# Gated layer of chunked RWKV recurrence, strided attention and squared-ReLU feed-forward

A Trainium2 kernel in Tile, and a series of changes to it. Each change is traced through the code, then its result is given.

The kernel normalises the input and projects it through weights split into high and low `F32R` parts, which a ring of DMA loads feeds. It then runs a three-group attention, a 16-chunk RWKV recurrence, gates, an output projection and a squared-ReLU feed-forward. `Project` stores per-chunk operands in DRAM tiles (`AR_d`, `AK_d`, `TB_d`, `BKT_d`), `Inverse.unit` inverts the 64 by 64 blocks in `TB_d`, and `Chain` loads them chunk by chunk, carrying the state in rows of `SV`. `weave` interleaves Python generators by a modelled clock, and this sets the order in which instructions are written. PE and Pool keep that order under `manual_schedule`, the other engines may be reordered by Tile, and Tile adds the waits for data and for tile slots.

## The kernel

This version passes the check below. Parts that the changes do not touch are left out, as marked.

~~~python
from contextlib import ExitStack
import numpy as np
import concourse.bass as bass
import concourse.tile as tile
from concourse import mybir
from concourse.masks import make_identity
F32 = mybir.dt.float32
F32R = mybir.dt.float32r
AF = mybir.ActivationFunctionType
ALU = mybir.AluOpType
AX = mybir.AxisListType
PSUM = bass.MemoryType.PSUM
DRAM = bass.MemoryType.DRAM
S = 1024
D = 1024
NH = 16
C = 64
NM = 8
DECAY_C = float(np.exp(np.float64(-0.5)))
RWKV0 = 2304
GATE0 = 2304 + 3328
NEG = -1.0e30
DVE_LAG = 1.2
GROUPS = ((1, 8), (4, 2), (16, 1))
# ... lines 25 to 27 left out
def split_hi_lo(nc, raw, hi, lo):
    nc.scalar.copy(hi, raw)
    nc.vector.tensor_sub(lo, raw, hi)
class Side:
    def __init__(self, gen, share=None):
        self.gen, self.share, self.ready, self.spent = gen, share, 0.0, 0.0
    def step(self, t):
        x = next(self.gen, None)
        if x is None:
            self.gen = None
# ... lines 38 to 41 left out
        return t + cost
def weave(g, main, *sides, rest=()):
    spent = 0.0
    for s in sides:
        s.spent = 0.0
    for cost in main:
        g.clock += cost
        spent += cost
        for s in sides + rest:
            while s.gen is not None and s.ready <= g.clock and (s.share is None or s.spent < s.share * spent):
                g.clock = s.step(g.clock)
    while True:
        left = [s for s in sides if s.gen is not None]
        if not left:
            break
        s = min(left, key=lambda s: s.ready)
        g.clock = s.step(max(g.clock, s.ready))
def seq(*gens):
    for x in gens:
        yield from x
def constants(g, ins):
    nc, cp = g.nc, g.const
    g.ident = cp.tile([128, 128], F32, name="ident")
    make_identity(nc, g.ident)
    vrow = cp.tile([128, 128], F32, name="vrow")
    nc.sync.dma_start(vrow[0:V_N, :], ins["vecs"])
    with g.tc.tile_pool(name="ps_c", bufs=1, space=PSUM, reuse_waits="tile") as pp:
        pv = pp.tile([128, 512], F32, name="pv")
        nc.tensor.transpose(pv[:, 0:V_N], vrow[0:V_N, :], g.ident[0:V_N, 0:V_N])
        g.vec = cp.tile([128, V_N], F32, name="vec")
        nc.vector.tensor_copy(g.vec, pv[:, 0:V_N])
    v = g.vec
    g.omu = cp.tile([128, 26], F32, name="omu")
    nc.vector.tensor_scalar(g.omu, v[:, V_MU:V_MU + 26], -1.0, 1.0, op0=ALU.mult, op1=ALU.add)
    g.hw0 = cp.tile([128, 16], F32, name="hw0")
    nc.vector.tensor_scalar(g.hw0, v[:, V_W0:V_W0 + 16], 0.5, None, op0=ALU.mult)
    g.nkk = cp.tile([128, 8], F32, name="nkk")
    nc.vector.tensor_scalar(g.nkk, v[:, V_KK:V_KK + 8], -1.0, None, op0=ALU.mult)
    g.ka2 = cp.tile([128, 8], F32, name="ka2")
    nc.vector.tensor_scalar(g.ka2, v[:, V_KA:V_KA + 8], 0.5, None, op0=ALU.mult)
    g.ka1 = cp.tile([128, 8], F32, name="ka1")
    nc.vector.tensor_scalar(g.ka1, v[:, V_KA:V_KA + 8], -0.5, 1.0, op0=ALU.mult, op1=ALU.add)
    g.blk1 = cp.tile([128, 2], F32, name="blk1")
# ... lines 85 to 87 left out
    g.blkr = cp.tile([128, 8, 2], F32, name="blkr")
    nc.vector.tensor_mul(g.blkr, v[:, V_RK:V_RK + 8].unsqueeze(2).to_broadcast([128, 8, 2]),
                         g.blk1.unsqueeze(1).to_broadcast([128, 8, 2]))
    g.nhalf = cp.tile([128, 16], F32, name="nhalf")
    nc.vector.memset(g.nhalf, -0.5)
def inv_rms(g, src, sm, junk):
    nc = g.nc
    ms = sm.tile([128, 1], F32, name="ms")
    nc.scalar.activation(junk, src, AF.Square, accum_out=ms)
    mv = sm.tile([128, 1], F32, name="mv")
    nc.vector.tensor_scalar(mv, ms, 1.0 / D, 1.0e-6, op0=ALU.mult, op1=ALU.add)
    rs = sm.tile([128, 1], F32, name="rs")
    nc.gpsimd.tensor_tensor(rs, mv, g.nhalf[:, 0:1], ALU.pow)
    return rs
def rows_to_fm(g, j, xt, hi, lo, gain0, sm, ps, wk):
    nc = g.nc
    sq = wk.tile([128, 1024], F32, name="sq")
    rs = inv_rms(g, xt, sm, sq)
    xn = wk.tile([128, 1024], F32, name="xn")
    nc.vector.tensor_scalar(xn, xt, rs, None, op0=ALU.mult)
    for q in range(2):
        pt = ps.tile([128, 512], F32, name="pt")
# ... lines 110 to 114 left out
        yv = wk.tile([128, 4, 128], F32, name="yv")
# ... lines 116 to 119 left out
class Weights:
    def __init__(self, g, c, raw=3, split=2):
        self.g = g
        self.rawp = c.enter_context(g.tc.tile_pool(name="wraw", bufs=raw, reuse_waits="tile"))
        self.spl = c.enter_context(g.tc.tile_pool(name="wspl", bufs=split, reuse_waits="tile"))
        self.queue, self.raws, self.parts = [], [], []
        self.ahead = raw - 1
    def push(self, src, pool=None):
        self.queue.append((src, pool))
    def _load(self):
        src, pool = self.queue.pop(0)
        kt, n = src.shape[0] // 128, src.shape[1]
        raw = self.rawp.tile([128, kt, n], F32, name="raw", tag="raw")
        self.g.nc.sync.dma_start(raw, src.rearrange("(k p) n -> p k n", p=128))
        self.raws.append((raw, pool))
    def _split(self):
        raw, pool = self.raws.pop(0)
        pool = self.spl if pool is None else pool
        hi = pool.tile(list(raw.shape), F32R, name="whi", tag="whi")
        lo = pool.tile(list(raw.shape), F32R, name="wlo", tag="wlo")
        split_hi_lo(self.g.nc, raw, hi, lo)
        self.parts.append((hi, lo))
    def fill(self, split=1):
        while self.queue and len(self.raws) < self.ahead + (0 if self.parts else 1):
            self._load()
        while self.raws and len(self.parts) < split:
            self._split()
            if self.queue:
                self._load()
    def next(self, ahead=1):
        self.fill(1)
        part = self.parts.pop(0)
        self.fill(ahead)
        return part
HALF = (slice(0, 512), slice(512, 1024))
# ... lines 155 to 165 left out
def dense_fm(g, ps, part, xhi, xlo, use, halves=(0, 1), pd=None):
    if pd is None:
        pd = ps.tile([128, 1024], F32, name="pd")
# ... lines 169 to 175 left out
def input_norm(g, ins, hhi, hlo):
    nc, tc = g.nc, g.tc
    with ExitStack() as c:
        xp = c.enter_context(tc.tile_pool(name="in_x", bufs=8, reuse_waits="tile"))
        wk = c.enter_context(tc.tile_pool(name="in_wk", bufs=2, reuse_waits="tile"))
        sm = c.enter_context(tc.tile_pool(name="in_sm", bufs=8, reuse_waits="tile"))
        ps = c.enter_context(tc.tile_pool(name="in_ps", bufs=4, space=PSUM, reuse_waits="tile"))
        xts = []
        for j in range(8):
            xt = xp.tile([128, 1024], F32, name="xt")
            nc.sync.dma_start(xt, ins["x"][j * 128:(j + 1) * 128, :])
            xts.append(xt)
        for h in range(2):
            for j in range(4 * h, 4 * h + 4):
                sq = wk.tile([128, 1024], F32, name="sq")
                rs = inv_rms(g, xts[j], sm, sq)
                nc.vector.tensor_scalar(xts[j], xts[j], rs, None, op0=ALU.mult)
            for k in range(8):
                pt = ps.tile([128, 512], F32, name="pt")
# ... lines 195 to 199 left out
class Project:
    def __init__(self, g, ins, W, ps, hhi, hlo, c):
        self.g, self.ins, self.W, self.ps, self.hhi, self.hlo = g, ins, W, ps, hhi, hlo
        nc, tc = g.nc, g.tc
        self.fp = c.enter_context(tc.tile_pool(name="fp", bufs=2, reuse_waits="tile"))
        self.tp = tp = c.enter_context(tc.tile_pool(name="tp", bufs=1, reuse_waits="tile"))
        self.ps1 = c.enter_context(tc.tile_pool(name="ps_e", bufs=1, space=PSUM, reuse_waits="tile"))
        self.ps2 = c.enter_context(tc.tile_pool(name="ps_f", bufs=3, space=PSUM, reuse_waits="tile"))
        self.side = (slice(0, 64), slice(64, 128))
        self.w2a2 = tp.tile([128, 1024], F32, name="w2a2")
        nc.sync.dma_start(self.w2a2[0:64, :], ins["w_w2"])
        nc.sync.dma_start(self.w2a2[64:128, :], ins["w_a2"])
        rmask = tp.tile([128, 4, 64], F32, name="rmask")
        nc.gpsimd.memset(rmask, 1.0)
        nc.gpsimd.memset(rmask[:, :, 0:1], 0.0)
        self.rmask = rmask.rearrange("p c t -> p (c t)")
        self.mask = mask = tp.tile([128, 128], F32, name="mask")
        nc.gpsimd.memset(mask, 1.0)
        for r0 in (0, 64):
            for c0, base in ((0, -1), (64, 0)):
                blk = mask[r0:r0 + 64, c0:c0 + 64]
                nc.gpsimd.affine_select(blk, blk, pattern=[[1, 64]], compare_op=ALU.is_ge, fill=0.0, base=base,
                                        channel_multiplier=-1)
        self.G = tp.tile([128, 16, 65], F32, name="G")
        nc.gpsimd.memset(self.G[:, :, 0:1], 1.0)
        self.xw = tp.tile([128, 1024], F32, name="xw")
        self.done = {}
        cols = lambda b0: ins["w_in"][:, RWKV0 + b0:RWKV0 + b0 + 128]
        W.push(cols(3072))
        W.push(cols(3200))
        for m in range(NM):
            for i in (1, 0, 2):
                W.push(cols(i * 1024 + m * 128))
    def shift(self, pd, f, col):
        g, nc = self.g, self.g.nc
        t1 = self.tp.tile([128, 1024], F32, name="t1")
# ... lines 236 to 239 left out
    def lora(self):
        g, nc = self.g, self.g.nc
        pw, pg = self.W.next(2), self.W.next()
        pds = [self.ps.tile([128, 1024], F32, name="pd") for _ in range(2)]
        def use_g(pd):
            f = self.fp.tile([128, 1024], F32, name="f")
            self.shift(pd, f, 25)
            nc.scalar.activation(g.sfg, f, AF.Sigmoid)
        def use_w(pd):
            f = self.fp.tile([128, 1024], F32, name="f")
# ... lines 250 to 255 left out
    def decay(self, m):
# ... lines 257 to 259 left out
        G = self.G
        sg = tp.tile([128, 1024], F32, name="Gi")
        for hs in HALF:
            pu = self.ps1.tile([128, 512], F32, name="pu")
# ... lines 264 to 267 left out
        L = tp.tile([128, 1024], F32, name="L")
# ... lines 269 to 272 left out
        Gi = tp.tile([128, 1024], F32, name="Gi")
        nc.scalar.activation(Gi, L, AF.Exp, scale=DECAY_C)
        nc.gpsimd.tensor_copy(g.GC[:, m, :], G[:, :, 64])
        a = tp.tile([128, 1024], F32, name="a")
        for hs in HALF:
            pa = self.ps1.tile([128, 512], F32, name="pu")
# ... lines 279 to 281 left out
        q = self.fp.tile([128, 1024], F32, name="q")
# ... lines 283 to 285 left out
    def project(self, m):
        g, nc, tp, fp, side = self.g, self.g.nc, self.tp, self.fp, self.side
        c3 = lambda t: t.rearrange("p (c t) -> p c t", t=64)
        G = self.G
        AR = fp.tile([128, 16, 128], F32, name="AR")
        BK = fp.tile([128, 16, 128], F32, name="BK")
        sq = fp.tile([128, 1024], F32, name="sqk")
        kkc = g.vec[:, V_KK + m:V_KK + m + 1]
        out = {}
        def use_k(pd):
            Gi, a, q = self.prep
            fk = fp.tile([128, 1024], F32, name="f")
            self.shift(pd, fk, 8 + m)
            nc.scalar.activation(sq, fk, AF.Square, scale=kkc)
            nc.vector.scalar_tensor_tensor(AR[:, :, 0:64], c3(fk), g.nkk[:, m:m + 1], G[:, :, 0:64], op0=ALU.mult, op1=ALU.mult)
            nc.vector.scalar_tensor_tensor(a, fk, kkc, a, op0=ALU.mult, op1=ALU.mult)
            nc.vector.tensor_mul(q, q, fk)
            for hp in range(2):
                r = side[hp]
                nc.vector.tensor_mul(BK[r, :, side[hp]], c3(a)[r], c3(Gi)[r])
                nc.vector.tensor_mul(BK[r, :, side[1 - hp]], c3(q)[r], c3(Gi)[r])
        def use_r(pd):
            Gi, a, q = self.prep
            fr = fp.tile([128, 1024], F32, name="f")
            self.shift(pd, fr, m)
            nc.vector.tensor_mul(AR[:, :, 64:128], c3(fr), G[:, :, 1:65])
            nc.gpsimd.dma_start(g.AR_d[:, :, m, :], AR)
            nc.vector.scalar_tensor_tensor(q, q, g.vec[:, V_RK + m:V_RK + m + 1], fr, op0=ALU.mult, op1=ALU.mult)
            out["q"] = q
        def use_v(pd):
            fv = fp.tile([128, 1024], F32, name="f")
            self.shift(pd, fv, 16 + m)
            self.done[m] = (AR, BK, sq, out["q"], fv)
        for use in (use_k, use_r, use_v):
            yield from dense_fm(g, self.ps, self.W.next(), self.hhi, self.hlo, use)
    def finish(self, m):
# ... lines 322 to 324 left out
        VT = tp.tile([128, 8, 128], F32, name="VT")
        for h in range(2):
            pt = ps2.tile([128, 512], F32, name="pm")
            for i in range(4):
                J = h * 4 + i
# ... lines 330 to 333 left out
        s2 = tp.tile([128, 8, 2], F32, name="s2")
        for src, dst in ((sq, s2), (q, g.BON[:, :, 2 * m:2 * m + 2])):
            for h in range(2):
                pt = ps2.tile([128, 512], F32, name="pm")
                for i in range(4):
                    J = h * 4 + i
                    nc.tensor.transpose(pt[:, i * 128:(i + 1) * 128], src[:, J * 128:(J + 1) * 128], g.ident)
                nc.vector.tensor_reduce(dst[:, 4 * h:4 * h + 4, :], pt.rearrange("p (j h i) -> p j h i", h=2, i=64), axis=AX.X, op=ALU.add)
                yield 430.0
        nc.vector.tensor_scalar(s2, s2, 1.0e-24, None, op0=ALU.max)
        for e in range(2):
            for hp in range(2):
                nc.vector.reciprocal(g.INV2[side[hp], m, e::2], s2[side[e], :, hp])
        for b in range(4):
            csl = slice(4 * b, 4 * b + 4)
            AKs = fp.tile([128, 4, 128], F32, name="AKs")
            Bs = fp.tile([128, 4, 128], F32, name="Bs")
            BKs = fp.tile([128, 4, 128], F32, name="BKs")
            for hp in range(2):
                pt = ps2.tile([128, 512], F32, name="pm")
                for i in range(4):
                    cc = 4 * b + i
                    nc.tensor.matmul(pt[:, i * 128:(i + 1) * 128], BK[side[hp], cc, :], AR[side[hp], cc, :], start=True, stop=True)
                p3 = pt.rearrange("p (c t) -> p c t", c=4)
                for rows, dst in ((side[1 - hp], AKs), (side[hp], Bs)):
                    nc.vector.tensor_mul(dst[rows], p3[rows], mask[rows].unsqueeze(1).to_broadcast([64, 4, 128]))
                yield 860.0
            nc.gpsimd.dma_start(g.AK_d[:, csl, m, :], AKs)
            nc.gpsimd.dma_start(g.TB_d[:, csl, m, :], Bs)
            for hp in range(2):
                pt = ps2.tile([128, 512], F32, name="pm")
                for i in range(4):
                    cc = 4 * b + i
                    nc.tensor.transpose(pt[:, i * 64:(i + 1) * 64], BK[side[hp], cc, :], g.ident[side[hp], side[hp]])
                nc.scalar.copy(BKs[:, :, side[hp]], pt[:, 0:256].rearrange("p (c j) -> p c j", c=4))
                yield 220.0
            nc.scalar.dma_start(g.BKT_d[:, csl, m, :], BKs)
class Inverse:
    def __init__(self, g, c, ps):
        self.g, self.ps = g, ps
        self.one = c.enter_context(g.tc.tile_pool(name="inv1", bufs=1, reuse_waits="tile"))
    def unit(self, u):
        g, nc, one = self.g, self.g.nc, self.one
        Bt = self.one.tile([128, 32, 64], F32, name="Bt")
        for i in range(2):
            nc.sync.dma_start(Bt[:, i * 16:(i + 1) * 16, :], g.TB_d[:, :, 2 * u + i, 0:64])
        E = one.tile([128, 32, 32], F32, name="E")
        X = one.tile([128, 32, 32], F32, name="X")
        iT = one.tile([128, 32], F32, name="iT")
# ... lines 383 to 385 left out
        for hp, b, r in quads:
            nc.vector.transpose(E[r], Bt[r, :, 32 * b:32 * b + 32].rearrange("p m t -> p t m"))
            yield 0.0, DVE_LAG * 1140.0
        nc.vector.tensor_mul(E, E, iT.unsqueeze(2).to_broadcast([128, 32, 32]))
        nc.scalar.copy(X, E)
        yield 0.0, DVE_LAG * 1140.0
        tmp = one.tile([128, 256], F32, name="tmp")
        for s in range(1, 31):
            n = 31 - s
            tv = tmp[:, 0:n * s].rearrange("p (t k) -> p t k", k=s)
            nc.vector.tensor_mul(tv, E[:, s + 1:32, s:s + 1].to_broadcast([128, n, s]), X[:, s:s + 1, 0:s].to_broadcast([128, n, s]))
            nc.vector.tensor_add(X[:, s + 1:32, 0:s], X[:, s + 1:32, 0:s], tv)
            yield 0.0, DVE_LAG * 2 * (n * s + 70.0)
        nc.vector.memset(X.rearrange("p t s -> p (t s)")[:, ::33], 1.0)
        for hp, b, r in quads:
            if b == 0:
                nc.vector.transpose(E[r].rearrange("p m s -> p s m"), X[r].rearrange("p t s -> p s t"))
                yield 0.0, DVE_LAG * 1140.0
        half = [(slice(hp * 64, hp * 64 + 32), slice(hp * 64 + 32, hp * 64 + 64)) for hp in range(2)]
        for q in range(2):
            qs = slice(q * 16, (q + 1) * 16)
            pt = self.ps.tile([128, 512], F32, name="psc", bufs=2)
            for i in range(16):
                for r0, r1 in half:
                    nc.tensor.matmul(pt[r1, i * 32:(i + 1) * 32], Bt[r0, q * 16 + i, 32:64], E[r0, q * 16 + i, :], start=True, stop=True)
            for r0, r1 in half:
                nc.vector.tensor_mul(E[r1, qs, :], pt[r1, :].rearrange("p (m s) -> p m s", m=16),
                                     inv[r1, qs].unsqueeze(2).to_broadcast([32, 16, 32]))
            yield 0.0, DVE_LAG * 1140.0
        for hp, b, r in quads:
            nc.vector.transpose(Bt[r, :, 32 * b:32 * b + 32].rearrange("p m t -> p t m"), X[r])
            yield 0.0, DVE_LAG * 1140.0
        for q in range(2):
            qs = slice(q * 16, (q + 1) * 16)
            pt = self.ps.tile([128, 512], F32, name="psc", bufs=2)
            for i in range(16):
                for r0, r1 in half:
                    nc.tensor.matmul(pt[r0, i * 32:(i + 1) * 32], E[r1, q * 16 + i, :], Bt[r1, q * 16 + i, 32:64], start=True, stop=True)
            for r0, r1 in half:
                nc.scalar.copy(Bt[r0, qs, 32:64], pt[r0, :].rearrange("p (m s) -> p m s", m=16))
            yield 0.0, DVE_LAG * 1140.0
        for i in range(2):
            nc.scalar.dma_start(g.TB_d[:, :, 2 * u + i, 0:64], Bt[:, i * 16:(i + 1) * 16, :])
class Attention:
    def __init__(self, g, ins, W, ps_d, hhi, hlo, c):
        self.g, self.ins, self.W, self.ps_d, self.hhi, self.hlo = g, ins, W, ps_d, hhi, hlo
        tc = g.tc
        self.qkv = c.enter_context(tc.tile_pool(name="at_qkv", bufs=1, reuse_waits="tile"))
        self.wk = c.enter_context(tc.tile_pool(name="at_wk", bufs=3, reuse_waits="tile"))
        self.sm = c.enter_context(tc.tile_pool(name="at_sm", bufs=4, reuse_waits="tile"))
        self.keep = c.enter_context(tc.tile_pool(name="at_keep", bufs=1, reuse_waits="tile"))
        self.ps = c.enter_context(tc.tile_pool(name="at_ps", bufs=1, space=PSUM, reuse_waits="tile"))
        self.OT = []
        self.MDn = self.keep.tile([128, 3, 8, 8], F32, name="MDn")
# ... lines 440 to 448 left out
    def project(self, gi):
        g, nc, W = self.g, self.g.nc, self.W
        e = min(GROUPS[gi][0], 8)
        QT = self.qkv.tile([128, 2, 1024], F32, name="QT")
        KT = self.qkv.tile([128, 2, 1024], F32, name="KT")
        V = self.qkv.tile([128, 8, 256], F32, name="V")
        bias = self.qkv.tile([128, 4, 256], F32, name="bias")
        nc.sync.dma_start(bias, self.ins["bias"][gi].rearrange("h q k -> q h k"))
        self.cur = (QT, KT, V, bias)
        for dst, sc in ((QT, 0.125), (KT, 1.0)):
            for cq in range(2):
                def use(pd):
                    nc.scalar.activation(dst[:, cq, :].rearrange("p (r u) -> p r u", r=e),
                                         pd.rearrange("p (u r) -> p r u", r=e), AF.Copy, scale=sc)
                yield from dense_fm(g, self.ps_d, W.next(), self.hhi, self.hlo, use)
        p0 = W.next()
        parts = [p0, W.next(0)]
        upr = 1024 // e
        for jp in range(4):
            pd = self.ps_d.tile([128, 1024], F32, name="pd")
            for i in range(2):
                j = jp * 2 + i
                r, u0 = (j * 128) // upr, (j * 128) % upr
                tok = slice(e * u0 + r, e * (u0 + 127) + r + 1, e)
                ks = range(8)
                yield from mm3(nc, [pd[:, i * 512:i * 512 + 256]], [self.hhi[:, k, tok] for k in ks], [self.hlo[:, k, tok] for k in ks],
                               [[parts[k // 4][0][:, k % 4, :] for k in ks]], [[parts[k // 4][1][:, k % 4, :] for k in ks]])
            nc.scalar.copy(V[:, 2 * jp:2 * jp + 2, :], pd.rearrange("p (i x) -> p i x", i=2)[:, :, 0:256])
    def attend(self, gi):
# ... lines 478 to 481 left out
        OT = self.keep.tile([128, 2, 1024], F32, name=f"OT{gi}")
        MD = self.keep.tile([128, 8, 8], F32, name="MD", bufs=2)
        self.OT.append(OT)
        st = {}
        def scores(i):
# ... lines 487 to 489 left out
            psc = self.ps.tile([128, 512], F32, name="psc", bufs=2)
            nc.tensor.matmul(psc[:, c0:256], QT[rows, cq, j * 128:(j + 1) * 128],
                             KT[rows, cq, j * 128 - 128 + c0:(j + 1) * 128], start=True, stop=True)
            sc = wk.tile([128, 256], F32, name="sc")
            nc.vector.tensor_tensor_reduce(out=sc[:, c0:256], in0=psc[:, c0:256], in1=bias[:, h, c0:256], scale=1.0,
                                           scalar=-3.0e38, op0=ALU.add, op1=ALU.max, accum_out=MD[:, j, h:h + 1])
            nm = sm.tile([128, 1], F32, name="nm")
            nc.vector.tensor_scalar(nm, MD[:, j, h:h + 1], -1.0, None, op0=ALU.mult)
            p = wk.tile([128, 256], F32, name="p")
# ... lines 499 to 501 left out
        def flip(i):
            p, c0 = st[i]
            ppt = self.ps.tile([128, 512], F32, name="ppt")
            pT = wk.tile([128, 256], F32, name="pT")
# ... lines 506 to 510 left out
        def values(i):
# ... lines 512 to 514 left out
            if jj == 0 and hp == 0:
                st["po"] = self.ps.tile([128, 512], F32, name="po")
# ... lines 517 to 520 left out
            if jj == 3 and hp == 1:
                if e == 1:
                    nc.scalar.copy(OT[:, cq, half * 512:(half + 1) * 512], po)
                else:
                    nr = e // 2
                    nc.scalar.copy(OT[:, cq, :].rearrange("p (u r) -> p r u", r=e)[:, half * nr:(half + 1) * nr, :],
                                   po.rearrange("p (r u) -> p r u", r=nr))
            return 430.0 if c0 == 0 else 215.0
        units = [(cq, half, jj, hp) for cq in range(2) for half in range(2) for jj in range(4) for hp in range(2)]
        for n in range(len(units) + 3):
            if n < len(units):
                yield scores(units[n])
            if 0 <= n - 2 < len(units):
                yield flip(units[n - 2])
            if n >= 3:
                yield values(units[n - 3])
# ... lines 537 to 540 left out
    def combine(self, ahi, alo):
        g, nc, keep = self.g, self.g.nc, self.keep
        m = [self.MDn[:, gi, :, 0:4] for gi in range(3)]
        dn = [self.MDn[:, gi, :, 4:8] for gi in range(3)]
        mx = keep.tile([128, 8, 4], F32, name="mx")
        nc.vector.tensor_max(mx, m[0], m[1])
        nc.vector.tensor_max(mx, mx, m[2])
        al = keep.tile([128, 3, 8, 4], F32, name="al")
        ds = keep.tile([128, 8, 4], F32, name="ds")
        t = keep.tile([128, 8, 4], F32, name="dt")
        for gi in range(3):
            nc.vector.tensor_sub(al[:, gi], m[gi], mx)
            nc.scalar.activation(al[:, gi], al[:, gi], AF.Exp)
            dst = ds if gi == 0 else t
            nc.vector.tensor_mul(dst, al[:, gi], dn[gi])
            if gi:
                nc.vector.tensor_add(ds, ds, t)
        nc.vector.reciprocal(ds, ds)
        for gi in range(3):
            nc.vector.tensor_mul(al[:, gi], al[:, gi], ds)
        for cq in range(2):
            for half in range(2):
                n = cq * 2 + half
                axs = self.qkv.tile([128, 3, 4, 2, 64], F32, name="axs", tag=("QT", "KT")[n % 2])
                at = self.qkv.tile([128, 2, 512], F32, name="at", tag=("V", "bias")[n % 2])
                acc, tm = at[:, 0, :], at[:, 1, :]
                for gi in range(3):
                    ax = axs[:, gi]
                    nc.gpsimd.tensor_copy(ax, al[:, gi, half * 4:half * 4 + 4, cq * 2:cq * 2 + 2].unsqueeze(3).to_broadcast([128, 4, 2, 64]))
                    pa = self.ps.tile([128, 512], F32, name="psc", bufs=2)
                    for i in range(4):
                        nc.tensor.transpose(pa[:, i * 128:(i + 1) * 128], ax[:, i].rearrange("p h x -> p (h x)"), g.ident)
                    ts = HALF[half]
                    if gi == 0:
                        nc.vector.tensor_mul(acc, self.OT[gi][:, cq, ts], pa)
                    else:
                        nc.vector.tensor_mul(tm, self.OT[gi][:, cq, ts], pa)
                        nc.vector.tensor_add(acc, acc, tm)
                    yield 430.0
                split_hi_lo(nc, acc, ahi[:, cq, ts], alo[:, cq, ts])
class Gates:
    def __init__(self, g, ins, W, hhi, hlo):
        self.g, self.ins, self.W, self.hhi, self.hlo = g, ins, W, hhi, hlo
# ... lines 584 to 586 left out
    def gate(self, ci, pool, tag="gs"):
        g, nc = self.g, self.g.nc
        def use(pd):
            gs = pool.tile([128, 1024], F32, name="gs", tag=tag)
            nc.scalar.activation(gs, pd, AF.Identity, bias=g.vec[:, V_BG + ci:V_BG + ci + 1])
            nc.scalar.dma_start(g.G_d[ci], gs)
        yield from dense_fm(g, g.ps_d, self.W.next(), self.hhi, self.hlo, use)
    def attention(self, ci, pool, ahi, alo):
        g, nc = self.g, self.g.nc
        gs = pool.tile([128, 1024], F32, name="gs")
# ... lines 597 to 602 left out
class Chain:
    def __init__(self, g, ins, c):
        self.g = g
        nc, tc = g.nc, g.tc
        self.ld = c.enter_context(tc.tile_pool(name="ch_ld", bufs=2, reuse_waits="tile"))
        self.one = one = c.enter_context(tc.tile_pool(name="ch_one", bufs=1, reuse_waits="tile"))
        self.two = c.enter_context(tc.tile_pool(name="ch_two", bufs=2, reuse_waits="tile"))
        self.ps = c.enter_context(tc.tile_pool(name="ch_ps", bufs=1, space=PSUM, reuse_waits="tile"))
        self.wg = one.tile([128, 1024], F32, name="wg")
        nc.sync.dma_start(self.wg, ins["w_g2"])
        self.lnw = one.tile([128, 1024], F32, name="lnw")
        self.lnb = one.tile([128, 1024], F32, name="lnb")
        nc.sync.dma_start(self.lnw, ins["ln_x_w"].unsqueeze(0).to_broadcast([128, 1024]))
        nc.sync.dma_start(self.lnb, ins["ln_x_b"].unsqueeze(0).to_broadcast([128, 1024]))
        self.side = (slice(0, 64), slice(64, 128))
        self.tiles = {}
        self.yt = {}
        self.done, self.posted = [], 0
    def load(self, c):
        g, nc, side = self.g, self.g.nc, self.side
        U = self.ld.tile([128, 2, 8, 128], F32, name="U")
        SV = self.ld.tile([128, 2, 8, 64], F32, name="SV")
        BKT = self.ld.tile([128, 8, 128], F32, name="BKT")
        TB = self.ld.tile([128, 8, 128], F32, name="TB")
        vd = g.V_d[c * 64:(c + 1) * 64, :].rearrange("t (m h i) -> t h m i", m=8, h=2)
        for hp in range(2):
            nc.sync.dma_start(U[side[hp], hp], g.AR_d[side[hp], c])
            nc.sync.dma_start(U[side[1 - hp], hp], g.AK_d[side[1 - hp], c])
            nc.sync.dma_start(SV[side[1 - hp], hp], vd[:, hp])
        nc.sync.dma_start(TB, g.TB_d[:, c])
        nc.sync.dma_start(BKT, g.BKT_d[:, c])
        if c == 0:
            for hp in range(2):
                nc.gpsimd.memset(SV[side[hp], hp], 0.0)
        self.tiles[c] = (U, SV, BKT, TB)
    def chunk(self, c):
        g, nc, side = self.g, self.g.nc, self.side
        U, SV, BKT, TB = self.tiles.pop(c)
        e = c % 2
        if e == 0:
            self.yt[c // 2] = self.two.tile([128, 8, 2, 64], F32, name="yt")
        yt = self.yt[c // 2]
        m3 = lambda t: t.rearrange("p (m i) -> p m i", m=8)
        stG = self.two.tile([128, 8, 64], F32, name="stG", bufs=1)
        for hp in range(2):
            nc.gpsimd.tensor_mul(stG[side[hp]], SV[side[hp], hp], g.GC[side[hp], :, c].unsqueeze(2).to_broadcast([64, 8, 64]))
        heads = [(m, hp, slice(m * 64, (m + 1) * 64)) for m in range(8) for hp in range(2)]
        pr = self.ps.tile([128, 512], F32, name="pr")
        py = self.ps.tile([128, 512], F32, name="py")
        for m, hp, w in heads:
            nc.tensor.matmul(pr[side[hp], w], U[:, hp, m, 0:64], SV[:, hp, m, :], start=True, stop=True)
        RS = self.two.tile([128, 8, 64], F32, name="RS")
        nc.vector.tensor_mul(RS, m3(pr), g.INV2[:, :, c].unsqueeze(2).to_broadcast([128, 8, 64]))
        yield 1260.0, 0.0
        for m, hp, w in heads:
            nc.tensor.matmul(py[side[hp], w], U[:, hp, m, 64:128], SV[:, hp, m, :], start=(m == 0), stop=False)
        yield 1260.0, 400.0
        pz = self.ps.tile([128, 512], F32, name="pr")
        for m, hp, w in heads:
            nc.tensor.matmul(pz[side[hp], w], TB[side[hp], m, 0:64], RS[side[hp], m, :], start=True, stop=True)
        nc.scalar.copy(SV[side[0], 0].rearrange("p m i -> p (m i)"), pz[side[0], :])
        nc.vector.tensor_copy(SV[side[1], 1].rearrange("p m i -> p (m i)"), pz[side[1], :])
        yield 1260.0, 1600.0
        pst = self.ps.tile([128, 512], F32, name="pst")
        for m, hp, w in heads:
            nc.tensor.matmul(pst[side[hp], w], BKT[:, m, hp * 64:hp * 64 + 64], SV[:, hp, m, :], start=True, stop=True)
        if c < 15:
            nxt = self.tiles[c + 1][1]
            stt = self.two.tile([128, 8, 64], F32, name="stt", bufs=1)
            nc.vector.tensor_mul(stt, m3(pst), g.GC[:, :, c].unsqueeze(2).to_broadcast([128, 8, 64]))
            for hp in range(2):
                nc.vector.tensor_add(nxt[side[hp], hp], stt[side[hp]], stG[side[hp]])
        yield 1260.0, 0.0
        for m, hp, w in heads:
            nc.tensor.matmul(py[side[hp], w], TB[side[hp], m, 64:128], SV[side[hp], hp, m, :], start=False, stop=(m == 7))
        for hp in range(2):
            nc.scalar.copy(yt[side[e], :, hp, :], m3(py[side[hp], :]))
        yield 1260.0, 1000.0
    def post(self, J):
        g, nc, one, two = self.g, self.g.nc, self.one, self.two
        ts = slice(J * 128, (J + 1) * 128)
        vt = one.tile([128, 16, 64], F32, name="vt")
# ... lines 685 to 689 left out
        mu = two.tile([128, 16], F32, name="mu")
# ... lines 691 to 693 left out
        y2 = one.tile([128, 16, 64], F32, name="y2")
        nc.scalar.activation(y2, yt, AF.Square)
        va = two.tile([128, 16], F32, name="va")
        nc.vector.tensor_reduce(va, y2, axis=AX.X, op=ALU.add)
        nc.vector.tensor_scalar(va, va, 1.0 / 64, 64.0e-5, op0=ALU.mult, op1=ALU.add)
        rs = two.tile([128, 16], F32, name="rs")
# ... lines 700 to 704 left out
        for cs in HALF:
            pg = self.ps.tile([128, 512], F32, name="po")
# ... lines 707 to 709 left out
        oT = one.tile([128, 8, 128], F32, name="y2")
        for q in range(2):
            pt = self.ps.tile([128, 512], F32, name="po")
            for i in range(4):
                k = q * 4 + i
                nc.tensor.transpose(pt[:, i * 128:(i + 1) * 128], yf[:, k * 128:(k + 1) * 128], g.ident)
            nc.scalar.copy(oT[:, q * 4:q * 4 + 4, :].rearrange("p k t -> p (k t)"), pt)
            yield 430.0, 1000.0
        nc.scalar.dma_start(g.O_d[:, :, ts], oT)
    def run(self):
        self.load(0)
        yield 0.0, 12000.0
        for c in range(16):
            if c < 15:
                self.load(c + 1)
            while c // 2 - 2 >= self.posted:
                yield 0.0, 500.0
            yield from self.chunk(c)
            if c % 2:
                self.done.append(c // 2)
    def posts(self):
        for J in range(8):
            while J not in self.done:
                yield 0.0, 1000.0
            yield from self.post(J)
            self.posted += 1
def load_branch(g, wk, ohi, olo, half):
    nc = g.nc
    for q in range(4):
        ks = slice(q * 2, q * 2 + 2)
        orw = wk.tile([128, 2, 512], F32, name="orw")
        nc.sync.dma_start(orw, g.O_d[:, ks, HALF[half]])
        split_hi_lo(nc, orw, ohi[:, ks, HALF[half]], olo[:, ks, HALF[half]])
def merge(g, W, ohi, olo, mhi, mlo, wk):
    nc = g.nc
    def start(ci):
        gr = wk.tile([128, 1024], F32, name="gr")
        nc.sync.dma_start(gr, g.G_d[8 + ci])
        ga = wk.tile([128, 1024], F32, name="ga")
# ... lines 749 to 758 left out
    pds = [g.ps_d.tile([128, 1024], F32, name="pd") for _ in range(2)]
# ... lines 760 to 764 left out
class OutProject:
    def __init__(self, g, ins, mhi, mlo, c):
        self.g, self.ins, self.mhi, self.mlo = g, ins, mhi, mlo
        tc = g.tc
        self.wk = c.enter_context(tc.tile_pool(name="op_wk", bufs=2, reuse_waits="tile"))
        self.sm = c.enter_context(tc.tile_pool(name="op_sm", bufs=4, reuse_waits="tile"))
        self.ps = c.enter_context(tc.tile_pool(name="op_ps", bufs=2, space=PSUM, reuse_waits="tile"))
        self.gp = self.wk.tile([128, 1024], F32, name="gp", bufs=1)
        g.nc.sync.dma_start(self.gp, ins["norm_mix_post"].unsqueeze(0).to_broadcast([128, 1024]))
        self.xts, self.yps, self.xn = {}, {}, {}
    def load(self, j):
        self.xts[j] = self.wk.tile([128, 1024], F32, name="xt")
        self.g.nc.sync.dma_start(self.xts[j], self.ins["x"][j * 128:(j + 1) * 128, :])
    def products(self, j, w):
        g, nc = self.g, self.g.nc
        self.yps[j] = yp = g.ps_d.tile([128, 1024], F32, name="pd")
# ... lines 781 to 784 left out
    def norms(self, j):
        g, nc, wk, sm = self.g, self.g.nc, self.wk, self.sm
        yp, xt = self.yps.pop(j), self.xts.pop(j)
        sq = wk.tile([128, 1024], F32, name="sq")
# ... lines 789 to 792 left out
        sq = wk.tile([128, 1024], F32, name="sq")
        rs = inv_rms(g, xt, sm, sq)
        xn = wk.tile([128, 1024], F32, name="xn")
        nc.vector.tensor_scalar(xn, xt, rs, None, op0=ALU.mult)
        self.xn[j] = xn
    def flip(self, j):
# ... lines 799 to 801 left out
        for q in range(2):
            pt = self.ps.tile([128, 512], F32, name="pt")
# ... lines 804 to 807 left out
            yv = self.wk.tile([128, 4, 128], F32, name="yv")
# ... lines 809 to 812 left out
    def run(self, w):
        for j in range(3):
            self.load(j)
        for _ in zip(self.products(0, w), self.products(1, w)):
            pass
        self.norms(0)
        self.norms(1)
        for j in range(2, 8):
            if j < 7:
                self.load(j + 1)
            for _ in self.products(j, w):
                pass
            if j == 2:
                self.flip(0)
            self.flip(j - 1)
            self.norms(j)
class Ffn:
    NB = 4
    def __init__(self, g, ins, W, hhi, hlo, c):
        self.g, self.ins, self.W, self.hhi, self.hlo = g, ins, W, hhi, hlo
        tc = g.tc
        self.fp = c.enter_context(tc.tile_pool(name="ff_f", bufs=self.NB, reuse_waits="tile"))
        self.wk = c.enter_context(tc.tile_pool(name="ff_wk", bufs=2, reuse_waits="tile"))
        self.w2p = c.enter_context(tc.tile_pool(name="ff_w2", bufs=self.NB, reuse_waits="tile"))
        self.f, self.w2 = [], []
        for ft in range(32):
            W.push(ins["w_ffn1"][:, ft * 128:(ft + 1) * 128])
            W.push(ins["w_ffn2"][ft * 128:(ft + 1) * 128, :], self.w2p)
    def use(self, pd):
        nc = self.g.nc
        fr = self.wk.tile([128, 1024], F32, name="fr")
        nc.scalar.activation(fr, pd, AF.Relu)
        nc.vector.tensor_mul(fr, fr, fr)
        fh = self.fp.tile([128, 1024], F32R, name="fh")
        fl = self.fp.tile([128, 1024], F32R, name="fl")
        split_hi_lo(nc, fr, fh, fl)
        self.f.append((fh, fl))
    def first(self, flip):
# ... lines 851 to 855 left out
        pds = [g.ps_d.tile([128, 1024], F32, name="pd") for _ in range(2)]
# ... lines 857 to 862 left out
    def run(self, c, out):
        g, nc, tc, W = self.g, self.g.nc, self.g.tc, self.W
        one = c.enter_context(tc.tile_pool(name="ff_one", bufs=1, reuse_waits="tile"))
        sm = c.enter_context(tc.tile_pool(name="ff_sm", bufs=4, reuse_waits="tile"))
        ps2 = c.enter_context(tc.tile_pool(name="ff_ps2", bufs=2, space=PSUM, reuse_waits="tile"))
        gp = one.tile([128, 1024], F32, name="gp")
        nc.sync.dma_start(gp, self.ins["norm_ffn_post"].unsqueeze(0).to_broadcast([128, 1024]))
        acc = one.tile([128, 8, 1024], F32, name="acc")
        for b in range(8):
            while len(self.f) < self.NB:
                for _ in dense_fm(g, g.ps_d, W.next(), self.hhi, self.hlo, self.use):
                    pass
                self.w2.append(W.next())
            f, w2 = self.f, self.w2
            self.f, self.w2 = [], []
            if b == 7:
                xts = []
                for j in range(3):
                    xts.append(self.load_x1(j))
            for j in range(8):
                ts = slice(j * 128, (j + 1) * 128)
                po = ps2.tile([128, 1024], F32, name="po")
                xh, xl = [x[0][:, ts] for x in f], [x[1][:, ts] for x in f]
                for hs in ((0, 1),) if b < 7 else ((0,), (1,)):
                    run_all(mm3(nc, [po[:, HALF[h]] for h in hs], xh, xl, [[x[0][:, 0, HALF[h]] for x in w2] for h in hs],
                                [[x[1][:, 0, HALF[h]] for x in w2] for h in hs]))
                a = acc[:, j, :]
                if b == 0:
                    nc.scalar.copy(a, po)
                elif b < 7:
                    nc.vector.tensor_add(a, a, po)
                else:
                    ms = sm.tile([128, 2], F32, name="ms2")
                    t = self.wk.tile([128, 1024], F32, name="t", tag="fr")
                    for h, hs in enumerate(HALF):
                        nc.vector.tensor_add(a[:, hs], a[:, hs], po[:, hs])
                        nc.scalar.activation(t[:, hs], a[:, hs], AF.Square, accum_out=ms[:, h:h + 1])
                        nc.vector.tensor_mul(a[:, hs], a[:, hs], gp[:, hs])
                    mv = sm.tile([128, 1], F32, name="mv")
                    nc.vector.tensor_add(mv, ms[:, 0:1], ms[:, 1:2])
                    nc.vector.tensor_scalar(mv, mv, 1.0 / D, 1.0e-6, op0=ALU.mult, op1=ALU.add)
                    rs = sm.tile([128, 1], F32, name="rs")
                    nc.gpsimd.tensor_tensor(rs, mv, g.nhalf[:, 0:1], ALU.pow)
                    xt = xts[j]
                    for hs in HALF:
                        nc.vector.scalar_tensor_tensor(xt[:, hs], a[:, hs], rs, xt[:, hs], op0=ALU.mult, op1=ALU.add)
                        nc.sync.dma_start(out[ts, hs], xt[:, hs])
                    if j < 5:
                        xts.append(self.load_x1(j + 3))
    def load_x1(self, j):
        xt = self.W.rawp.tile([128, 1024], F32, name="xt", tag="raw")
        self.g.nc.sync.dma_start(xt, self.g.X1_d[j * 128:(j + 1) * 128, :])
        return xt
def run_all(gen):
    for _ in gen:
        pass
def layer(tc, ins, out):
# ... lines 920 to 922 left out
    pool = lambda c, name, bufs=1, **k: c.enter_context(tc.tile_pool(name=name, bufs=bufs, reuse_waits="tile", **k))
    with ExitStack() as c:
        g.const = pool(c, "const", side="left")
        dr = c.enter_context(tc.tile_pool(name="dr", bufs=1, space=DRAM))
        for n in ("AR_d", "AK_d", "TB_d", "BKT_d"):
            setattr(g, n, dr.tile([128, 16, 8, 128], F32, name=n))
        g.V_d = dr.tile([1024, 1024], F32, name="V_d")
        g.O_d = dr.tile([128, 8, 1024], F32, name="O_d")
        g.G_d = dr.tile([16, 128, 1024], F32, name="G_d")
        g.X1_d = dr.tile([1024, 1024], F32, name="X1_d")
        g.MD_d = [dr.tile([1024, 8], F32, name=f"MD_d{i}") for i in range(3)]
        constants(g, ins)
        c.enter_context(tc.manual_schedule(engines={mybir.EngineType.PE, mybir.EngineType.Pool}))
        with tc.using_default_side("left"):
            W = Weights(g, c)
        hs = ExitStack()
        hp = pool(hs, "hp", side="left")
        hhi = hp.tile([128, 8, 1024], F32R, name="hhi")
        hlo = hp.tile([128, 8, 1024], F32R, name="hlo")
# ... lines 942 to 946 left out
        with ExitStack() as c1:
            cp = pool(c1, "rw_small")
            g.GC = cp.tile([128, 8, 16], F32, name="GC")
            g.INV2 = cp.tile([128, 8, 16], F32, name="INV2")
            g.BON = cp.tile([128, 8, 16], F32, name="BON")
            g.sfg = cp.tile([128, 1024], F32, name="sfg")
# ... lines 953 to 961 left out
            ahi = ap.tile([128, 2, 1024], F32R, name="ahi")
            alo = ap.tile([128, 2, 1024], F32R, name="alo")
            gp = pool(c1, "gate", bufs=2)
            with ExitStack() as c2:
# ... lines 966 to 968 left out
                for gi in range(3):
                    at.push(gi)
                    for ci in plan[gi]:
                        gt.push(ci)
                for ci in (15, 0, 1, 2, 3, 4, 5, 6, 7):
                    gt.push(ci)
                for ci in range(8):
                    W.push(ins["w_att_branch"][:, ci * 128:(ci + 1) * 128])
                for ci in range(8):
                    W.push(ins["w_rwkv_branch"][:, ci * 128:(ci + 1) * 128])
                invs = Side(seq(*[inv.unit(u) for u in range(4)]))
                for gi in range(3):
                    weave(g, at.project(gi), rest=(invs,))
                    weave(g, seq(*[gt.gate(ci, gp) for ci in plan[gi]]), Side(at.attend(gi), (1.7, 1.3, 0.9)[gi]), rest=(invs,))
                weave(g, gt.gate(15, gp), Side(at.combine(ahi, alo), 0.4), invs)
            with ExitStack() as c2:
                ch = Chain(g, ins, c2)
                run, posts = Side(ch.run()), Side(ch.posts())
                weave(g, seq(*[gt.gate(ci, gp) for ci in range(8)]), rest=(run, posts))
                hs.close()
                with tc.using_default_side("left"):
                    op = pool(os, "op")
                    owk = pool(os, "owk", bufs=2)
                ohi = op.tile([128, 8, 1024], F32R, name="ohi")
                olo = op.tile([128, 8, 1024], F32R, name="olo")
                weave(g, seq(*[gt.attention(ci, gp, ahi, alo) for ci in range(8)]), run, posts)
        load_branch(g, owk, ohi, olo, 0)
        load_branch(g, owk, ohi, olo, 1)
        mp = pool(c, "mp")
        mhi = mp.tile([128, 8, 1024], F32R, name="mhi")
        mlo = mp.tile([128, 8, 1024], F32R, name="mlo")
# ... lines 1000 to 1018 left out
_PLAIN = ("x", "w_in", "w_w2", "w_a2", "w_g2", "ln_x_w", "ln_x_b", "norm_mix_post", "norm_ffn_post",
          "w_att_branch", "w_rwkv_branch", "w_out", "w_ffn1", "w_ffn2")
_VECS = ("norm_mix_pre", "shift_mu", "w0", "a0", "k_k", "k_a", "r_k", "b_gate", "norm_ffn_pre")
# ... lines 1022 to 1043 left out
def kernel(**inputs):
# ... lines 1045 to 1048 left out
    for name, a in _layout(inputs).items():
        arrays[f"in_{name}"] = np.ascontiguousarray(a)
        ins[name] = nc.dram_tensor(f"in_{name}", a.shape, mybir.dt.from_np(a.dtype), kind="ExternalInput").ap()
    out = nc.dram_tensor("out_0", (1, S, D), F32, kind="ExternalOutput").ap()
# ... lines 1053 to 1057 left out
~~~

## The check

Each version is built for the chip and then run in the instruction-level simulator with its race detector on. The run must end, and the outputs must be finite and agree with the reference within bounds. A version can fail by a data race (a PSUM bank conflict among them), a semaphore race, a deadlock, NaN or inf, wrong values, a read of memory that it has not written, or a refusal by the build. The simulator fills memory that was never written with NaN and refuses most reads of bytes that still belong to an earlier tile. Tile gives a tile its slot at its first write; tiles of one tag take their slots in the order in which the code first writes them, while other ready work may be reordered; a deadlock over slots is found when the kernel is built.

## Change 1, to the kernel above

~~~diff
--- before.py
+++ after.py
@@ -20,7 +20,8 @@
 RWKV0 = 2304
 GATE0 = 2304 + 3328
 NEG = -1.0e30
-DVE_LAG = 1.2
+DVE_LAG = 2.0
+URGENT = 400
 GROUPS = ((1, 8), (4, 2), (16, 1))
 V_GP, V_MU, V_W0, V_A0, V_KK, V_KA, V_RK, V_BG, V_GF, V_N = 0, 8, 34, 42, 50, 58, 66, 74, 90, 98
 class Ctx:
@@ -349,6 +350,8 @@
             AKs = fp.tile([128, 4, 128], F32, name="AKs")
             Bs = fp.tile([128, 4, 128], F32, name="Bs")
             BKs = fp.tile([128, 4, 128], F32, name="BKs")
+            BKg = fp.tile([128, 4, 128], F32, name="BKg")
+            nc.gpsimd.tensor_mul(BKg, BK[:, csl, :], g.GC[:, m, csl].unsqueeze(2).to_broadcast([128, 4, 128]))
             for hp in range(2):
                 pt = ps2.tile([128, 512], F32, name="pm")
                 for i in range(4):
@@ -385,17 +388,17 @@
         nc.vector.transpose(iT, inv)
         for hp, b, r in quads:
             nc.vector.transpose(E[r], Bt[r, :, 32 * b:32 * b + 32].rearrange("p m t -> p t m"))
-            yield 0.0, DVE_LAG * 1140.0
+            yield 1140.0
         nc.vector.tensor_mul(E, E, iT.unsqueeze(2).to_broadcast([128, 32, 32]))
         nc.scalar.copy(X, E)
-        yield 0.0, DVE_LAG * 1140.0
+        yield 1140.0
         tmp = one.tile([128, 256], F32, name="tmp")
         for s in range(1, 31):
             n = 31 - s
             tv = tmp[:, 0:n * s].rearrange("p (t k) -> p t k", k=s)
             nc.vector.tensor_mul(tv, E[:, s + 1:32, s:s + 1].to_broadcast([128, n, s]), X[:, s:s + 1, 0:s].to_broadcast([128, n, s]))
             nc.vector.tensor_add(X[:, s + 1:32, 0:s], X[:, s + 1:32, 0:s], tv)
-            yield 0.0, DVE_LAG * 2 * (n * s + 70.0)
+            yield 2 * (n * s + 70.0)
         nc.vector.memset(X.rearrange("p t s -> p (t s)")[:, ::33], 1.0)
         for hp, b, r in quads:
             if b == 0:
@@ -528,12 +531,11 @@
             return 430.0 if c0 == 0 else 215.0
         units = [(cq, half, jj, hp) for cq in range(2) for half in range(2) for jj in range(4) for hp in range(2)]
         for n in range(len(units) + 3):
-            if n < len(units):
-                yield scores(units[n])
-            if 0 <= n - 2 < len(units):
-                yield flip(units[n - 2])
-            if n >= 3:
-                yield values(units[n - 3])
+            for f, lag in ((scores, 0), (flip, 2), (values, 3)):
+                if 0 <= n - lag < len(units):
+                    with g.tc.high_priority(offset=URGENT):
+                        cost = f(units[n - lag])
+                    yield cost
         md = g.MD_d[gi].rearrange("(w p r) x -> p r w x", r=e, p=128)
         for w in range(tpr):
             nc.sync.dma_start(md[:, :, w, :], MD.rearrange("p (r w) x -> p r w x", r=e)[:, :, w, :])
@@ -558,6 +560,7 @@
         nc.vector.reciprocal(ds, ds)
         for gi in range(3):
             nc.vector.tensor_mul(al[:, gi], al[:, gi], ds)
+        yield 0.0, 8000.0
         for cq in range(2):
             for half in range(2):
                 n = cq * 2 + half
@@ -566,7 +569,8 @@
                 acc, tm = at[:, 0, :], at[:, 1, :]
                 for gi in range(3):
                     ax = axs[:, gi]
-                    nc.gpsimd.tensor_copy(ax, al[:, gi, half * 4:half * 4 + 4, cq * 2:cq * 2 + 2].unsqueeze(3).to_broadcast([128, 4, 2, 64]))
+                    eng = nc.vector if gi == 1 else nc.gpsimd
+                    eng.tensor_copy(ax, al[:, gi, half * 4:half * 4 + 4, cq * 2:cq * 2 + 2].unsqueeze(3).to_broadcast([128, 4, 2, 64]))
                     pa = self.ps.tile([128, 512], F32, name="psc", bufs=2)
                     for i in range(4):
                         nc.tensor.transpose(pa[:, i * 128:(i + 1) * 128], ax[:, i].rearrange("p h x -> p (h x)"), g.ident)
@@ -576,7 +580,7 @@
                     else:
                         nc.vector.tensor_mul(tm, self.OT[gi][:, cq, ts], pa)
                         nc.vector.tensor_add(acc, acc, tm)
-                    yield 430.0
+                    yield 430.0, 1500.0
                 split_hi_lo(nc, acc, ahi[:, cq, ts], alo[:, cq, ts])
 class Gates:
     def __init__(self, g, ins, W, hhi, hlo):
@@ -645,7 +649,7 @@
         m3 = lambda t: t.rearrange("p (m i) -> p m i", m=8)
         stG = self.two.tile([128, 8, 64], F32, name="stG", bufs=1)
         for hp in range(2):
-            nc.gpsimd.tensor_mul(stG[side[hp]], SV[side[hp], hp], g.GC[side[hp], :, c].unsqueeze(2).to_broadcast([64, 8, 64]))
+            nc.vector.tensor_mul(stG[side[hp]], SV[side[hp], hp], g.GC[side[hp], :, c].unsqueeze(2).to_broadcast([64, 8, 64]))
         heads = [(m, hp, slice(m * 64, (m + 1) * 64)) for m in range(8) for hp in range(2)]
         pr = self.ps.tile([128, 512], F32, name="pr")
         py = self.ps.tile([128, 512], F32, name="py")
@@ -668,10 +672,8 @@
             nc.tensor.matmul(pst[side[hp], w], BKT[:, m, hp * 64:hp * 64 + 64], SV[:, hp, m, :], start=True, stop=True)
         if c < 15:
             nxt = self.tiles[c + 1][1]
-            stt = self.two.tile([128, 8, 64], F32, name="stt", bufs=1)
-            nc.vector.tensor_mul(stt, m3(pst), g.GC[:, :, c].unsqueeze(2).to_broadcast([128, 8, 64]))
             for hp in range(2):
-                nc.vector.tensor_add(nxt[side[hp], hp], stt[side[hp]], stG[side[hp]])
+                nc.vector.tensor_add(nxt[side[hp], hp], m3(pst[side[hp], :]), stG[side[hp]])
         yield 1260.0, 0.0
         for m, hp, w in heads:
             nc.tensor.matmul(py[side[hp], w], TB[side[hp], m, 64:128], SV[side[hp], hp, m, :], start=False, stop=(m == 7))
@@ -724,7 +726,13 @@
                 self.load(c + 1)
             while c // 2 - 2 >= self.posted:
                 yield 0.0, 500.0
-            yield from self.chunk(c)
+            steps = self.chunk(c)
+            while True:
+                with self.g.tc.high_priority(offset=URGENT):
+                    x = next(steps, None)
+                if x is None:
+                    break
+                yield x
             if c % 2:
                 self.done.append(c // 2)
     def posts(self):
@@ -980,7 +988,7 @@
                 for gi in range(3):
                     weave(g, at.project(gi), rest=(invs,))
                     weave(g, seq(*[gt.gate(ci, gp) for ci in plan[gi]]), Side(at.attend(gi), (1.7, 1.3, 0.9)[gi]), rest=(invs,))
-                weave(g, gt.gate(15, gp), Side(at.combine(ahi, alo), 0.4), invs)
+                weave(g, gt.gate(15, gp), Side(at.combine(ahi, alo)), invs)
             with ExitStack() as c2:
                 ch = Chain(g, ins, c2)
                 run, posts = Side(ch.run()), Side(ch.posts())
~~~

The change sets new pacing costs, adds `high_priority` around attention and chunk steps, moves some `gpsimd` work to `nc.vector`, writes a new tile `BKg`, and adds `pst` to `stG` without `stt`. Two things are to be checked: whether the `pst` term reaches the next `SV` scaled once by `g.GC`, and whether `psc` slots are taken in an order the fixed PE order can serve.

In `chunk`, `pst` is the product of `BKT` and `SV`, and `load` fills `BKT` from `g.BKT_d`. `finish` still builds that buffer by transposing `BK[side[hp], cc, :]`. The new `BKg`, which is `BK` times `g.GC`, is written by `nc.gpsimd.tensor_mul` and read by no line. With `stt` gone, `stG` carries one factor of `g.GC` and the `pst` term carries none.

Each `psc` tile in `unit`, `scores` and `combine` gets its PE writes and its reader before the next yield. PE keeps code order, so its two slots always come free. This place holds.

`BK` is scaled by `Gi`, an `AF.Exp` with `scale=DECAY_C`, about 0.607; `GC` was what brought that back. Where `L` reaches 32 in a chunk, the excess is e^19.4, about 2.7e8. The next chunk feeds the state through `pr`, `RS` and `pz` into `pst` again, so it compounds: three updates give 1.9e25. `post` squares `yt`, and 3.6e50 exceeds fp32's 3.4e38, so the squares of `yt` become infinite.

Verdict: it produces NaN or inf.

Result: the version produced NaN or inf.

~~~text
NonfiniteError: dt.float32@yt_8330_set:[[1024, 128], [1, 1024]]_acted has 66700 nonfinite elements, 50.8880615234375%
~~~

## Change 2, to the kernel above

~~~diff
--- before.py
+++ after.py
@@ -20,7 +20,8 @@
 RWKV0 = 2304
 GATE0 = 2304 + 3328
 NEG = -1.0e30
-DVE_LAG = 1.2
+DVE_LAG = 2.0
+URGENT = 400
 GROUPS = ((1, 8), (4, 2), (16, 1))
 V_GP, V_MU, V_W0, V_A0, V_KK, V_KA, V_RK, V_BG, V_GF, V_N = 0, 8, 34, 42, 50, 58, 66, 74, 90, 98
 class Ctx:
@@ -349,6 +350,8 @@
             AKs = fp.tile([128, 4, 128], F32, name="AKs")
             Bs = fp.tile([128, 4, 128], F32, name="Bs")
             BKs = fp.tile([128, 4, 128], F32, name="BKs")
+            BKg = fp.tile([128, 4, 128], F32, name="BKg")
+            nc.gpsimd.tensor_mul(BKg, BK[:, csl, :], g.GC[:, m, csl].unsqueeze(2).to_broadcast([128, 4, 128]))
             for hp in range(2):
                 pt = ps2.tile([128, 512], F32, name="pm")
                 for i in range(4):
@@ -364,7 +367,7 @@
                 pt = ps2.tile([128, 512], F32, name="pm")
                 for i in range(4):
                     cc = 4 * b + i
-                    nc.tensor.transpose(pt[:, i * 64:(i + 1) * 64], BK[side[hp], cc, :], g.ident[side[hp], side[hp]])
+                    nc.tensor.transpose(pt[:, i * 64:(i + 1) * 64], BKg[side[hp], i, :], g.ident[side[hp], side[hp]])
                 nc.scalar.copy(BKs[:, :, side[hp]], pt[:, 0:256].rearrange("p (c j) -> p c j", c=4))
                 yield 220.0
             nc.scalar.dma_start(g.BKT_d[:, csl, m, :], BKs)
@@ -528,12 +531,11 @@
             return 430.0 if c0 == 0 else 215.0
         units = [(cq, half, jj, hp) for cq in range(2) for half in range(2) for jj in range(4) for hp in range(2)]
         for n in range(len(units) + 3):
-            if n < len(units):
-                yield scores(units[n])
-            if 0 <= n - 2 < len(units):
-                yield flip(units[n - 2])
-            if n >= 3:
-                yield values(units[n - 3])
+            for f, lag in ((scores, 0), (flip, 2), (values, 3)):
+                if 0 <= n - lag < len(units):
+                    with g.tc.high_priority(offset=URGENT):
+                        cost = f(units[n - lag])
+                    yield cost
         md = g.MD_d[gi].rearrange("(w p r) x -> p r w x", r=e, p=128)
         for w in range(tpr):
             nc.sync.dma_start(md[:, :, w, :], MD.rearrange("p (r w) x -> p r w x", r=e)[:, :, w, :])
@@ -558,6 +560,7 @@
         nc.vector.reciprocal(ds, ds)
         for gi in range(3):
             nc.vector.tensor_mul(al[:, gi], al[:, gi], ds)
+        yield 0.0, 8000.0
         for cq in range(2):
             for half in range(2):
                 n = cq * 2 + half
@@ -566,7 +569,8 @@
                 acc, tm = at[:, 0, :], at[:, 1, :]
                 for gi in range(3):
                     ax = axs[:, gi]
-                    nc.gpsimd.tensor_copy(ax, al[:, gi, half * 4:half * 4 + 4, cq * 2:cq * 2 + 2].unsqueeze(3).to_broadcast([128, 4, 2, 64]))
+                    eng = nc.vector if gi == 1 else nc.gpsimd
+                    eng.tensor_copy(ax, al[:, gi, half * 4:half * 4 + 4, cq * 2:cq * 2 + 2].unsqueeze(3).to_broadcast([128, 4, 2, 64]))
                     pa = self.ps.tile([128, 512], F32, name="psc", bufs=2)
                     for i in range(4):
                         nc.tensor.transpose(pa[:, i * 128:(i + 1) * 128], ax[:, i].rearrange("p h x -> p (h x)"), g.ident)
@@ -576,7 +580,7 @@
                     else:
                         nc.vector.tensor_mul(tm, self.OT[gi][:, cq, ts], pa)
                         nc.vector.tensor_add(acc, acc, tm)
-                    yield 430.0
+                    yield 430.0, 1500.0
                 split_hi_lo(nc, acc, ahi[:, cq, ts], alo[:, cq, ts])
 class Gates:
     def __init__(self, g, ins, W, hhi, hlo):
@@ -645,7 +649,7 @@
         m3 = lambda t: t.rearrange("p (m i) -> p m i", m=8)
         stG = self.two.tile([128, 8, 64], F32, name="stG", bufs=1)
         for hp in range(2):
-            nc.gpsimd.tensor_mul(stG[side[hp]], SV[side[hp], hp], g.GC[side[hp], :, c].unsqueeze(2).to_broadcast([64, 8, 64]))
+            nc.vector.tensor_mul(stG[side[hp]], SV[side[hp], hp], g.GC[side[hp], :, c].unsqueeze(2).to_broadcast([64, 8, 64]))
         heads = [(m, hp, slice(m * 64, (m + 1) * 64)) for m in range(8) for hp in range(2)]
         pr = self.ps.tile([128, 512], F32, name="pr")
         py = self.ps.tile([128, 512], F32, name="py")
@@ -668,10 +672,8 @@
             nc.tensor.matmul(pst[side[hp], w], BKT[:, m, hp * 64:hp * 64 + 64], SV[:, hp, m, :], start=True, stop=True)
         if c < 15:
             nxt = self.tiles[c + 1][1]
-            stt = self.two.tile([128, 8, 64], F32, name="stt", bufs=1)
-            nc.vector.tensor_mul(stt, m3(pst), g.GC[:, :, c].unsqueeze(2).to_broadcast([128, 8, 64]))
             for hp in range(2):
-                nc.vector.tensor_add(nxt[side[hp], hp], stt[side[hp]], stG[side[hp]])
+                nc.vector.tensor_add(nxt[side[hp], hp], m3(pst[side[hp], :]), stG[side[hp]])
         yield 1260.0, 0.0
         for m, hp, w in heads:
             nc.tensor.matmul(py[side[hp], w], TB[side[hp], m, 64:128], SV[side[hp], hp, m, :], start=False, stop=(m == 7))
@@ -724,7 +726,13 @@
                 self.load(c + 1)
             while c // 2 - 2 >= self.posted:
                 yield 0.0, 500.0
-            yield from self.chunk(c)
+            steps = self.chunk(c)
+            while True:
+                with self.g.tc.high_priority(offset=URGENT):
+                    x = next(steps, None)
+                if x is None:
+                    break
+                yield x
             if c % 2:
                 self.done.append(c // 2)
     def posts(self):
@@ -980,7 +988,7 @@
                 for gi in range(3):
                     weave(g, at.project(gi), rest=(invs,))
                     weave(g, seq(*[gt.gate(ci, gp) for ci in plan[gi]]), Side(at.attend(gi), (1.7, 1.3, 0.9)[gi]), rest=(invs,))
-                weave(g, gt.gate(15, gp), Side(at.combine(ahi, alo), 0.4), invs)
+                weave(g, gt.gate(15, gp), Side(at.combine(ahi, alo)), invs)
             with ExitStack() as c2:
                 ch = Chain(g, ins, c2)
                 run, posts = Side(ch.run()), Side(ch.posts())
~~~

The change transposes `BKg`, a copy of `BK` multiplied by `g.GC`, into `BKT_d`, drops `stt`, and alters priorities, engines and pacing in attention and the chain. Two things are to be checked: whether scaling by channel before the transpose equals the scaling of `pst` it replaces, and whether high-priority `scores`, `flip`, `values` and `chunk` steps leave a slot order free of deadlock.

`BKg` is `BK[:, csl, :]` times `g.GC[:, m, csl]`, one value per channel partition and chunk, broadcast over 128 columns. `decay(m)` writes that `GC` row before `finish(m)` uses it: `finish(m)` needs the `BK` of `project(m)`, which needs the `Gi` of `decay(m)`. The transpose turns channels into columns of `BKT`, and `pst[side[hp], w]` sums over its rows, so channel is the output partition. `GC[p, m, c]` is constant in that sum and factors out: each `pst` row carries it once, as `stt` did. `AK_d` and `TB_d` still come from unscaled `BK`. `m3(pst[side[hp], :])` is 64 by 8 by 64, matching `nxt[side[hp], hp]` and `stG[side[hp]]`.

The new loop in `attend` keeps the order `scores`, `flip`, `values` and the same bounds, and both `high_priority` blocks close before the yield. PE and Pool keep code order. `BKg` has two slots in `fp`, and a later Pool write to a slot waits for transposes earlier in the code. Each `psc` tile of `scores`, `unit` and `combine` meets its reader before the next yield; `flip(n)` is issued before `scores(n + 3)`, so three `p` slots suffice. In `chunk`, `RS` reads `pr` before `pz` takes its slot, and the closing copies free `py`. The `posted` wait still protects the two `yt` slots.

Verdict: it passes the check.

Result: the version passed the check.

## Change 3, on top of change 2

~~~diff
--- before.py
+++ after.py
@@ -672,8 +672,10 @@
             nc.tensor.matmul(pst[side[hp], w], BKT[:, m, hp * 64:hp * 64 + 64], SV[:, hp, m, :], start=True, stop=True)
         if c < 15:
             nxt = self.tiles[c + 1][1]
+            stt = self.two.tile([128, 8, 64], F32, name="stt", bufs=1)
+            nc.vector.tensor_mul(stt, m3(pst), g.GC[:, :, c].unsqueeze(2).to_broadcast([128, 8, 64]))
             for hp in range(2):
-                nc.vector.tensor_add(nxt[side[hp], hp], m3(pst[side[hp], :]), stG[side[hp]])
+                nc.vector.tensor_add(nxt[side[hp], hp], stt[side[hp]], stG[side[hp]])
         yield 1260.0, 0.0
         for m, hp, w in heads:
             nc.tensor.matmul(py[side[hp], w], TB[side[hp], m, 64:128], SV[side[hp], hp, m, :], start=False, stop=(m == 7))
~~~

The change restores the tile `stt`, which holds `pst` multiplied by `g.GC`, and adds it to `stG` to form the next state. Two things are to be checked: whether the `pst` term carries exactly one factor of `g.GC` given what `finish` stores in `BKT_d`, and whether the single `stt` slot is released before the next chunk first writes it.

In the version it starts from, `finish` transposes `BKg[side[hp], i, :]` into the `BKs` tile that goes to `g.BKT_d`. `BKg` is `BK` times `g.GC[:, m, csl]`, so `BKT` already holds one factor per channel. `pst` sums over the rows of `BKT`, and its partition is that same channel, so it leaves PE scaled once. The restored line multiplies it by `g.GC[:, :, c]` again. The `pst` term has the factor squared, while `stG` has it once.

`stt` has one slot. Its writer `nc.vector.tensor_mul` and its two readers, the `tensor_add` lines, stand in the same step of `chunk`. The next chunk writes a new tile only after those readers in the code, so the slot is released without a circle.

Chunk 0 starts from the `memset` state and is right. Its exit state, and each later one, gets the new contribution shrunk by an extra `GC`, so `pr` and `py` of chunks 1 to 15 read a state that has too little of it. A decay keeps every value finite; tokens from 64 on come out wrong.

Verdict: it gives wrong values.

Result: the version gave wrong values.

~~~text
output 0 (1, 1024, 1024): relative error 1.584e-01 (under 2e-2 is asked for); farthest at (0, 704, 987): 1.559746503829956 for -1.0322215557098389
~~~

## Change 4, to the kernel above

~~~diff
--- before.py
+++ after.py
@@ -395,12 +395,12 @@
             tv = tmp[:, 0:n * s].rearrange("p (t k) -> p t k", k=s)
             nc.vector.tensor_mul(tv, E[:, s + 1:32, s:s + 1].to_broadcast([128, n, s]), X[:, s:s + 1, 0:s].to_broadcast([128, n, s]))
             nc.vector.tensor_add(X[:, s + 1:32, 0:s], X[:, s + 1:32, 0:s], tv)
-            yield 0.0, DVE_LAG * 2 * (n * s + 70.0)
+            yield 2 * (n * s + 70.0)
         nc.vector.memset(X.rearrange("p t s -> p (t s)")[:, ::33], 1.0)
         for hp, b, r in quads:
             if b == 0:
                 nc.vector.transpose(E[r].rearrange("p m s -> p s m"), X[r].rearrange("p t s -> p s t"))
-                yield 0.0, DVE_LAG * 1140.0
+                yield 1140.0
         half = [(slice(hp * 64, hp * 64 + 32), slice(hp * 64 + 32, hp * 64 + 64)) for hp in range(2)]
         for q in range(2):
             qs = slice(q * 16, (q + 1) * 16)
@@ -411,10 +411,10 @@
             for r0, r1 in half:
                 nc.vector.tensor_mul(E[r1, qs, :], pt[r1, :].rearrange("p (m s) -> p m s", m=16),
                                      inv[r1, qs].unsqueeze(2).to_broadcast([32, 16, 32]))
-            yield 0.0, DVE_LAG * 1140.0
+            yield 1140.0
         for hp, b, r in quads:
             nc.vector.transpose(Bt[r, :, 32 * b:32 * b + 32].rearrange("p m t -> p t m"), X[r])
-            yield 0.0, DVE_LAG * 1140.0
+            yield 1140.0
         for q in range(2):
             qs = slice(q * 16, (q + 1) * 16)
             pt = self.ps.tile([128, 512], F32, name="psc", bufs=2)
~~~

The change replaces several two-value yields in `Inverse.unit` with single costs, so those steps advance the clock and carry no separate lag. Two things are to be checked: whether `Side.step` and `weave` handle a bare cost from `invs` like a pair, and whether the resulting issue order of `psc` tiles and PE matmuls lets every slot be released without a circular wait.

`weave` reads only `gen`, `ready`, `share` and `spent` of a side, and sets `g.clock` to what `step` returns, `t + cost`. The kernel already sends bare costs through `Side`: `combine` has `yield 430.0`, and `attend` yields the plain return of `values`. Pairs from `unit` use the same `step`. A bare cost thus moves the clock where the pair set a delay. `invs` has no `share`, so this alters when its next piece is written among the gate and attention pieces, and nothing within a unit.

In `unit`, each `psc` tile gets its 32 matmuls and both readers before a yield. In `scores` the matmul and its `tensor_tensor_reduce` are likewise in one call, and in `combine` the transposes and the multiply precede the yield. PE keeps code order, so a new `psc` write waits only for readers of a tile written earlier. Those need `Bt`, `E`, `at` or the `sc` slots; `flip(n)` comes before `scores(n + 3)`, so the three `p` slots come free too. No wait points forward. The last weave with `invs` as a side drains it before `Chain` loads `TB_d`.

Verdict: it passes the check.

Result: the version passed the check.

## Change 5, to the kernel above

~~~diff
--- before.py
+++ after.py
@@ -668,10 +668,8 @@
             nc.tensor.matmul(pst[side[hp], w], BKT[:, m, hp * 64:hp * 64 + 64], SV[:, hp, m, :], start=True, stop=True)
         if c < 15:
             nxt = self.tiles[c + 1][1]
-            stt = self.two.tile([128, 8, 64], F32, name="stt", bufs=1)
-            nc.vector.tensor_mul(stt, m3(pst), g.GC[:, :, c].unsqueeze(2).to_broadcast([128, 8, 64]))
             for hp in range(2):
-                nc.vector.tensor_add(nxt[side[hp], hp], stt[side[hp]], stG[side[hp]])
+                nc.vector.tensor_add(nxt[side[hp], hp], m3(pst[side[hp], :]), stG[side[hp]])
         yield 1260.0, 0.0
         for m, hp, w in heads:
             nc.tensor.matmul(py[side[hp], w], TB[side[hp], m, 64:128], SV[side[hp], hp, m, :], start=False, stop=(m == 7))
~~~

The change removes `stt` and its multiply by `g.GC`, and adds `pst` read directly from PSUM to `stG` to form the next `SV` rows. Two things are to be checked: whether the `pst` term of the state still carries its per-channel decay from some other place, and whether `m3(pst[side[hp], :])` matches the rows and layout of `nxt[side[hp], hp]`.

`load` fills `BKT` from `g.BKT_d`, and `finish` builds that buffer by transposing `BK[side[hp], cc, :]`. `BK` holds `a` and `q` times `Gi`, an `AF.Exp` with `scale=DECAY_C`, and no line multiplies it by `g.GC`. The deleted `stt` line was the only place where `pst` met `GC`. The old state still gets its factor in `stG`; the `pst` term now has none.

The layout is right. The matmuls write `pst[side[hp], w]` with `w` 64 columns per `m`, so `m3(pst[side[hp], :])` is 64 by 8 by 64 on the rows of `nxt[side[hp], hp]` and `stG[side[hp]]`. VectorE takes one PSUM input here, which it may.

The missing factor compounds, because the next chunk reads the state through `pr`, `RS` and `pz` and feeds the result into `pst` again. Where `L` reaches 32 in a chunk, `Gi` is e^19.4, about 2.7e8. Chunk 3 starts after three updates, at 1.9e25. `nc.scalar.activation(y2, yt, AF.Square)` in `post` then forms 3.6e50, past fp32's 3.4e38, so the squares of `yt` are infinite.

Verdict: it produces NaN or inf.

Result: the version produced NaN or inf.

~~~text
NonfiniteError: dt.float32@yt_8266_set:[[1024, 128], [1, 1024]]_acted has 66700 nonfinite elements, 50.8880615234375%
~~~
